# Start-up of the first feed-forward block: PE warm-up, input loading and transposition, and the schedule of the first two weight chunks

A Trainium2 kernel in Tile, reviewed for correctness before it was run.

## The reference

~~~python
import math
import jax, jax.numpy as jnp
from jax import lax
import numpy as np
D_MODEL = 1024
BATCH = 1
SEQ = 256
DEPTH = 2
HEAD_DIM = 64
N_DIFF_HEADS = 4
DIFF_QK_WIDTH = N_DIFF_HEADS * 2 * HEAD_DIM
DIFF_V_WIDTH = N_DIFF_HEADS * 2 * HEAD_DIM
N_DIL_HEADS = 8
DIL_WIDTH = N_DIL_HEADS * HEAD_DIM
MIX_WIDTH = DIFF_V_WIDTH + DIL_WIDTH
PROJ_WIDTH = 2 * DIFF_QK_WIDTH + DIFF_V_WIDTH + 3 * DIL_WIDTH
DIL_PATTERNS = ((128, 1), (512, 4), (2048, 16))
Q_BLOCK = 128
D_FF = 2816
ROPE_THETA = 10000.0
EPS = 1e-6
SUBLN_EPS = 1e-5
LAMBDA_STD = 0.1
NEG_INF = -1e30
kernel_name = 'hybrid_diffattn_dilated_macaron'
def rmsnorm(x, g, eps=EPS):
    xf = x.astype(jnp.float32)
    y = xf * lax.rsqrt(jnp.mean(xf * xf, axis=-1, keepdims=True) + eps)
    return (y * g.astype(jnp.float32)).astype(x.dtype)
def swiglu(x, w_gate, w_up, w_down):
    return (jax.nn.silu(x @ w_gate) * (x @ w_up)) @ w_down
def rope_tables(positions):
    inv = 1.0 / (ROPE_THETA ** (jnp.arange(0, HEAD_DIM, 2, dtype=jnp.float32) / HEAD_DIM))
    ang = positions.astype(jnp.float32)[:, None] * inv[None, :]
    return jnp.cos(ang), jnp.sin(ang)
def apply_rope(t, cos, sin):
    t1, t2 = jnp.split(t.astype(jnp.float32), 2, axis=-1)
    c = cos[None, :, None, :]
    s = sin[None, :, None, :]
    return jnp.concatenate([t1 * c - t2 * s, t1 * s + t2 * c], axis=-1).astype(t.dtype)
def diff_attention(q, k, v, lam):
    B, S, H, _, E = q.shape
    nb = S // Q_BLOCK
    scale = E ** -0.5
    vf = v.astype(jnp.float32)
    kpos = jnp.arange(S)
    qb = q.reshape(B, nb, Q_BLOCK, H, 2, E).transpose(1, 0, 2, 3, 4, 5)
    def one_block(args):
        qblk, b = args
        s = jnp.einsum('bqhcd,bkhcd->bhcqk', qblk, k, preferred_element_type=jnp.float32) * scale
        qpos = b * Q_BLOCK + jnp.arange(Q_BLOCK)
        causal = kpos[None, :] <= qpos[:, None]
        s = jnp.where(causal[None, None, None], s, NEG_INF)
        p = jax.nn.softmax(s, axis=-1)
        a = p[:, :, 0] - lam * p[:, :, 1]
        return jnp.einsum('bhqk,bkhe->bqhe', a, vf)
    out = lax.map(one_block, (qb, jnp.arange(nb)))
    return out.transpose(1, 0, 2, 3, 4).reshape(B, S, H, 2 * E)
def dilated_branch(q, k, v, window, dilation):
    B, S, H, E = q.shape
    n = window // dilation
    L = S // dilation
    Lp = -(-L // n) * n
    nb = Lp // n
    def to_blocks(t):
        t = t.reshape(B, L, dilation, H, E).transpose(0, 2, 1, 3, 4)
        t = jnp.pad(t, ((0, 0), (0, 0), (0, Lp - L), (0, 0), (0, 0)))
        return t.reshape(B, dilation, nb, n, H, E)
    def band(t):
        prev = jnp.pad(t, ((0, 0), (0, 0), (1, 0), (0, 0), (0, 0), (0, 0)))[:, :, :-1]
        return jnp.concatenate([prev, t], axis=3)
    qb = to_blocks(q)
    kband = band(to_blocks(k))
    vband = band(to_blocks(v)).astype(jnp.float32)
    s = jnp.einsum('brnqhe,brnkhe->brnqhk', qb, kband, preferred_element_type=jnp.float32) * (E ** -0.5)
    qi = jnp.arange(n)[:, None] + n
    ki = jnp.arange(2 * n)[None, :]
    dist = qi - ki
    in_band = (dist >= 0) & (dist <= n)
    has_prev = (jnp.arange(nb) > 0)[:, None, None] | (ki >= n)[None]
    mask = in_band[None] & has_prev
    s = jnp.where(mask[None, None, :, :, None, :], s, NEG_INF)
    m = jnp.max(s, axis=-1)
    p = jnp.exp(s - m[..., None])
    den = jnp.sum(p, axis=-1)
    o = jnp.einsum('brnqhk,brnkhe->brnqhe', p, vband) / den[..., None]
    def from_blocks(t):
        t = t.reshape(B, dilation, Lp, H, -1)[:, :, :L]
        return t.transpose(0, 2, 1, 3, 4).reshape(B, S, H, -1)
    return from_blocks(o), from_blocks(m[..., None])[..., 0], from_blocks(den[..., None])[..., 0]
def dilated_mixture(q, k, v):
    outs = [dilated_branch(q, k, v, w, d) for (w, d) in DIL_PATTERNS]
    m_all = jnp.max(jnp.stack([m for (_, m, _) in outs], axis=0), axis=0)
    wts = [den * jnp.exp(m - m_all) for (_, m, den) in outs]
    num = sum(w[..., None] * o for w, (o, _, _) in zip(wts, outs))
    return num / sum(wts)[..., None]
def mixer(h, cos, sin, w_in, w_out, lq1, lk1, lq2, lk2, subln_gain, dil_gain, lam_init):
    B, S, _ = h.shape
    proj = h @ w_in
    o1 = DIFF_QK_WIDTH
    o2 = o1 + DIFF_QK_WIDTH
    o3 = o2 + DIFF_V_WIDTH
    o4 = o3 + DIL_WIDTH
    o5 = o4 + DIL_WIDTH
    dq, dk, dv, aq, ak, av = jnp.split(proj, [o1, o2, o3, o4, o5], axis=-1)
    dq = apply_rope(dq.reshape(B, S, 2 * N_DIFF_HEADS, HEAD_DIM), cos, sin).reshape(B, S, N_DIFF_HEADS, 2, HEAD_DIM)
    dk = apply_rope(dk.reshape(B, S, 2 * N_DIFF_HEADS, HEAD_DIM), cos, sin).reshape(B, S, N_DIFF_HEADS, 2, HEAD_DIM)
    dv = dv.reshape(B, S, N_DIFF_HEADS, 2 * HEAD_DIM)
    lam = (jnp.exp(jnp.sum(lq1.astype(jnp.float32) * lk1.astype(jnp.float32)))
           - jnp.exp(jnp.sum(lq2.astype(jnp.float32) * lk2.astype(jnp.float32))) + lam_init)
    d_out = diff_attention(dq, dk, dv, lam)
    d_out = rmsnorm(d_out, subln_gain, SUBLN_EPS) * (1.0 - lam_init)
    d_out = d_out.reshape(B, S, DIFF_V_WIDTH)
    aq = apply_rope(aq.reshape(B, S, N_DIL_HEADS, HEAD_DIM), cos, sin)
    ak = apply_rope(ak.reshape(B, S, N_DIL_HEADS, HEAD_DIM), cos, sin)
    av = av.reshape(B, S, N_DIL_HEADS, HEAD_DIM)
    a_out = dilated_mixture(aq, ak, av).reshape(B, S, DIL_WIDTH)
    a_out = rmsnorm(a_out, dil_gain)
    merged = jnp.concatenate([d_out, a_out], axis=-1).astype(h.dtype)
    return merged @ w_out
def setup_inputs(seed: int = 0) -> dict:
    key = jax.random.key(seed)
    ks = jax.random.split(key, 24)
    f32 = jnp.float32
    def nrm(k, shape, scale):
        return jax.random.normal(k, shape, f32) * scale
    def gain(k, shape):
        return 1.0 + 0.02 * jax.random.normal(k, shape, f32)
    return {
        'x': jax.random.normal(ks[0], (BATCH, SEQ, D_MODEL), f32),
        'positions': jnp.arange(SEQ, dtype=jnp.int32),
        'ffn1_norm': gain(ks[1], (DEPTH, D_MODEL)),
        'ffn1_gate': nrm(ks[2], (DEPTH, D_MODEL, D_FF), D_MODEL ** -0.5),
        'ffn1_up': nrm(ks[3], (DEPTH, D_MODEL, D_FF), D_MODEL ** -0.5),
        'ffn1_down': nrm(ks[4], (DEPTH, D_FF, D_MODEL), D_FF ** -0.5),
        'mix_norm': gain(ks[5], (DEPTH, D_MODEL)),
        'w_in': nrm(ks[6], (DEPTH, D_MODEL, PROJ_WIDTH), D_MODEL ** -0.5),
        'lambda_q1': nrm(ks[7], (DEPTH, HEAD_DIM), LAMBDA_STD),
        'lambda_k1': nrm(ks[8], (DEPTH, HEAD_DIM), LAMBDA_STD),
        'lambda_q2': nrm(ks[9], (DEPTH, HEAD_DIM), LAMBDA_STD),
        'lambda_k2': nrm(ks[10], (DEPTH, HEAD_DIM), LAMBDA_STD),
        'subln_gain': gain(ks[11], (DEPTH, 2 * HEAD_DIM)),
        'dil_gain': gain(ks[12], (DEPTH, DIL_WIDTH)),
        'w_out': nrm(ks[13], (DEPTH, MIX_WIDTH, D_MODEL), MIX_WIDTH ** -0.5),
        'ffn2_norm': gain(ks[14], (DEPTH, D_MODEL)),
        'ffn2_gate': nrm(ks[15], (DEPTH, D_MODEL, D_FF), D_MODEL ** -0.5),
        'ffn2_up': nrm(ks[16], (DEPTH, D_MODEL, D_FF), D_MODEL ** -0.5),
        'ffn2_down': nrm(ks[17], (DEPTH, D_FF, D_MODEL), D_FF ** -0.5),
        'final_norm': gain(ks[18], (D_MODEL,)),
    }
def reference(x, positions, ffn1_norm, ffn1_gate, ffn1_up, ffn1_down, mix_norm, w_in,
              lambda_q1, lambda_k1, lambda_q2, lambda_k2, subln_gain, dil_gain, w_out,
              ffn2_norm, ffn2_gate, ffn2_up, ffn2_down, final_norm):
    cos, sin = rope_tables(positions)
    for l in range(DEPTH):
        lam_init = 0.8 - 0.6 * math.exp(-0.3 * l)
        x = x + 0.5 * swiglu(rmsnorm(x, ffn1_norm[l]), ffn1_gate[l], ffn1_up[l], ffn1_down[l])
        x = x + mixer(rmsnorm(x, mix_norm[l]), cos, sin, w_in[l], w_out[l],
                      lambda_q1[l], lambda_k1[l], lambda_q2[l], lambda_k2[l],
                      subln_gain[l], dil_gain[l], lam_init)
        x = x + 0.5 * swiglu(rmsnorm(x, ffn2_norm[l]), ffn2_gate[l], ffn2_up[l], ffn2_down[l])
    return rmsnorm(x, final_norm)
_drawn_inputs = setup_inputs
def setup_inputs(seed=0):
    import zlib
    import numpy as np
    out = dict(_drawn_inputs(seed))
    spreads = {}
    factors = {'ffn1_norm': 4.203,
     'lambda_q2': 5.68,
     'subln_gain': 19.28,
     'dil_gain': 16.077,
     'ffn2_norm': 6.978,
     'final_norm': 8.395}
    for name, (base, spread) in spreads.items():
        noise = np.random.default_rng([zlib.crc32(name.encode()), seed]).standard_normal(out[name].shape)
        drawn = base * np.exp(spread * noise) if base else spread * noise
        out[name] = __import__('jax').numpy.asarray(drawn.astype(out[name].dtype))
    for name, factor in factors.items():
        out[name] = (out[name] * factor).astype(out[name].dtype)
    return out
~~~

## The kernel before

This version passed the check below.

Parts that the change does not touch are left out, as marked.

~~~python
import math
from contextlib import ExitStack
import numpy as np
import concourse.bass as bass
import concourse.tile as tile
from concourse import mybir
from concourse.masks import make_identity
from concourse._compat import with_exitstack
F32 = mybir.dt.float32
F32R = mybir.dt.float32r
BF16 = mybir.dt.bfloat16
I32 = mybir.dt.int32
AF = mybir.ActivationFunctionType
ALU = mybir.AluOpType
AX = mybir.AxisListType
PSUM = bass.MemoryType.PSUM
P = 128
D = 1024
S = 256
DEPTH = 2
DFF = 2816
HD = 64
NH_DIFF = 4
NH_DIL = 8
PROJ = 3072
KD = D // P
KF = DFF // P
NT = S // P
THETA = 10000.0
EPS = 1e-6
SUBLN_EPS = 1e-5
NEG = -1e30
DIL_PATTERNS = ((128, 1), (512, 4), (2048, 16))
MAGIC = float(1.5 * 2**23)
GU = 256
ROOMS = (("A", 4), ("C", 4), ("F", 2), ("G", 1), ("H", 1), ("B", 4), ("D", 4), ("E", 2))
EARLY = "BDC"
HK = KF // 2
DOWN = [(0, 2)] + [(k, 4) for k in range(2, KF, 4)]
def _two_pi_parts():
    parts, rest = [], 2.0 * math.pi
    for n in (9, 21, 33, 45):
        c = math.floor(rest * 2.0**n) / 2.0**n
        parts.append(c)
        rest -= c
    return parts
WARM, X1, X2, X3 = 3, 3, 8, 13
CHUNKS = (("dil", "q"), ("dil", "k"), ("dif", "q"), ("dif", "k"), ("dif", "v"), ("dil", "v"))
STEPS = [(0, d, k) for k0 in (0, 4) for d in range(4) for k in (k0, k0 + 2)]
STEPS += [(c, d, k) for c in range(1, 4) for d in range(4) for k in range(0, KD, 2)]
STEPS += [(c, t, k) for c in range(4, 6) for t in range(NT) for k in range(KD)]
OUT = [(0, 0, d) for d in range(4)] + [(1, 0, d) for d in range(3)] + [(0, 1, d) for d in range(4)]
OUT += [(1, 0, 3)] + [(1, 1, d) for d in range(4)]
PLAN = {
    8: "tick",
    10: "norm",
    11: "tick tick",
    13: "tick",
    16: "table",
# ... lines 60 to 114 left out
def trunk_kernel(ctx: ExitStack, tc: tile.TileContext, a: dict, out: bass.AP):
    nc = tc.nc
    V, A, T, G = nc.vector, nc.scalar, nc.tensor, nc.gpsimd
    cpool = ctx.enter_context(tc.tile_pool(name="cpool", bufs=1))
    wpool = ctx.enter_context(tc.tile_pool(name="wpool", bufs=1))
    spool = ctx.enter_context(tc.tile_pool(name="spool", bufs=2))
    big = ctx.enter_context(tc.tile_pool(name="big", bufs=1))
    pp = ctx.enter_context(tc.tile_pool(name="pp", bufs=1, space=PSUM))
    def acc(name):
        return pp.tile([P, 512], F32, tag="acc", name=name, bufs=4)
    def trb(name):
        return pp.tile([P, 512], F32, tag="tr", name=name, bufs=2)
    def scb(name):
        return pp.tile([P, 512], F32, tag="sc", name=name, bufs=2)
    def room(tag, shape, dt, name):
        return big.tile([P, *shape], dt, tag=f"room{tag}", name=name)
    ENGINE, COPY = {"v": V, "p": G}, {"a": A.copy, "v": V.tensor_copy}
    ORDERED = {mybir.EngineType.PE, mybir.EngineType.DVE, mybir.EngineType.Activation}
    region = []
    def ordered(on):
# ... lines 135 to 137 left out
        else:
            region.pop().__exit__(None, None, None)
    norms = []
    def load_norm(i):
        norms.append(cpool.tile([2 * KD, P], F32, tag=f"norm{i}", name=f"norm{i}"))
        (nc.sync if i else nc.scalar).dma_start(
            norms[i], a[("ffn1_norm", "mix_norm", "ffn2_norm")[i]].rearrange("l (k p) -> (l k) p", p=P))
    load_norm(0)
    ident = cpool.tile([P, P], F32, tag="ident", name="ident")
    make_identity(nc, ident)
    xt = cpool.tile([P, NT, D], F32, tag="xt", name="xt")
    x = cpool.tile([P, KD, S], F32, tag="x", name="x")
    expo = cpool.tile([P, 4], F32, tag="expo", name="expo")
    V.memset(expo, -0.5)
    euler = cpool.tile([P, 2 * DEPTH], F32, tag="euler", name="euler")
    V.memset(euler, float(np.float32(math.e)))
    ones = cpool.tile([P, P], F32, tag="ones", name="ones")
    V.memset(ones, 1.0)
    A.copy(euler[:, 0:1], euler[:, 0:1])
    warm = trb("warm")
    for _ in range(WARM):
        T.matmul(warm[:, :P], ones, ones, start=True, stop=True)
    gains = cpool.tile([P, 6 * KD], F32, tag="gains", name="gains")
    stream = []
    for l in range(DEPTH):
        def ffn_w(gate, up, down, rows):
            for c in range(DFF // GU):
                for kh in range(2):
                    stream.append(("gu", (gate, up), l, c, kh))
            if rows:
                for kp in range(HK):
                    stream.append(("row", down, l, kp))
            else:
                for hf in range(2):
                    for k, n in DOWN:
                        stream.append(("half", down, l, hf, k, n))
        ffn_w("ffn1_gate", "ffn1_up", "ffn1_down", False)
        for c in (3, 4, 0, 1, 2, 5):
            for kh in range(2):
                stream.append(("col", "w_in", l, c, kh))
        for k in (0, 4):
            for hf in range(2):
                stream.append(("half", "w_out", l, hf, k, 4))
        ffn_w("ffn2_gate", "ffn2_up", "ffn2_down", l == DEPTH - 1)
    split, raws = [], []
    state = {"loaded": 0, "taken": 0, "freed": 0}
    def load(between=None):
        i = state["loaded"]
        state["loaded"] += 1
        s = stream[i]
        if 3 <= i < 3 + len(EARLY):
            raw = room(EARLY[i - 3], [2048], F32, f"raw{i}")
        else:
            raw = wpool.tile([P, 2048], F32, tag="raw", name=f"raw{i}", bufs=3)
        n = 2048
        if s[0] == "gu":
            (gate, up), l, c, kh = s[1:]
            r3 = raw.rearrange("p (k c) -> p k c", c=512)
            for k, nk in ((0, 1), (1, 1), (2, 2)) if i == 0 else ((0, 2), (2, 2)) if i == 1 else ((0, 4),):
                if between:
                    between()
                for j, w in enumerate((gate, up)):
                    nc.sync.dma_start(
                        r3[:, k:k + nk, j * GU:(j + 1) * GU],
                        a[w][l, kh * 512 + k * P:kh * 512 + (k + nk) * P, c * GU:(c + 1) * GU].rearrange(
                            "(k p) c -> p k c", p=P),
                    )
        elif s[0] == "col":
            w, l, c, kh = s[1:]
            nc.sync.dma_start(
                raw.rearrange("p (k c) -> p k c", c=512),
                a[w][l, kh * 512:(kh + 1) * 512, c * 512:(c + 1) * 512].rearrange("(k p) c -> p k c", p=P),
            )
        elif s[0] == "half":
            w, l, hf, k, nk = s[1:]
            n = nk * 512
            nc.sync.dma_start(
                raw[:, :n].rearrange("p (k c) -> p k c", c=512),
                a[w][l, k * P:(k + nk) * P, hf * 512:(hf + 1) * 512].rearrange("(k p) c -> p k c", p=P),
            )
        else:
# ... lines 219 to 222 left out
            )
        raws.extend((raw[:, h * 1024:(h + 1) * 1024], f"{i}{h}", s[0] == "col" and s[3] in (0, 1, 3, 4)) for h in range(n // 1024))
    def split_next(parts=1, low="v"):
        while not raws:
            load()
        raw, name, halves = raws.pop(0)
        hi = wpool.tile([P, 1024], F32R, tag="hi", name=f"hi{name}", bufs=8)
        lo = wpool.tile([P, 1024], F32R, tag="lo", name=f"lo{name}", bufs=8)
        split.append((hi, lo))
        out = []
        if halves:
            raw = raw.rearrange("p (h j e) -> p j h e", j=2, e=32)
            hi, lo = (v.rearrange("p (j h e) -> p j h e", j=2, e=32) for v in (hi, lo))
            out = [lambda: A.copy(hi, raw), lambda: ENGINE[low].tensor_sub(lo, raw, hi.bitcast(F32))]
            return out
        for p in range(parts):
            sl = slice(p * 1024 // parts, (p + 1) * 1024 // parts)
            out.append(lambda sl=sl: A.copy(hi[:, sl], raw[:, sl]))
            out.append(lambda sl=sl: ENGINE[low].tensor_sub(lo[:, sl], raw[:, sl], hi[:, sl].bitcast(F32)))
        return out
    total = sum(s[5] // 2 if s[0] == "half" else 2 for s in stream)
    def take(n):
        while len(split) < state["taken"] + n:
            for f in split_next():
                f()
        state["taken"] += n
        return split[state["taken"] - n:state["taken"]]
    def free(n):
        state["freed"] += n
    def tick(n, low="v"):
        got = []
        while len(got) < n and len(split) < min(state["freed"] + 8, total):
            got.append(split_next(low=low))
        return got
    def ticks(n, low="v"):
        for one in tick(n, low):
            for f in one:
                f()
# ... lines 261 to 264 left out
    def rstd_of(ss, n, eps, w, name):
        ms = spool.tile([P, 4], F32, tag="ms", name=f"ms_{name}", bufs=4)
        r = spool.tile([P, 4], F32, tag="rs", name=f"rs_{name}", bufs=4)
        V.tensor_scalar(ms[:, :w], ss[:, :w], 1.0 / n, eps, op0=ALU.mult, op1=ALU.add)
        G.tensor_tensor(r[:, :w], ms[:, :w], expo[:, :w], ALU.pow)
        return r
    def sumsq(src, n, name):
        ss = spool.tile([P, 4], F32, tag="ss", name=f"ss_{name}", bufs=4)
        junk = spool.tile([P, 512], BF16, tag="junk", name=f"junk_{name}", bufs=1)
        A.activation(junk[:, :n], src, AF.Square, accum_out=ss[:, 0:1])
        return ss
    class Normed:
        def __init__(self, gcol, name):
            self.gcol, self.name = gcol, name
            self.xs = [None] * KD
            self.r = self.row = self.sq = None
        def high(self, k, src):
            g = gains[:, self.gcol + k:self.gcol + k + 1]
            self.xs[k] = big.tile([P, 2, S], F32R, tag=f"xs{k}", name=f"xs{k}_{self.name}")
            A.activation(self.xs[k][:, 0], src, AF.Copy, scale=g)
        def low(self, k, src):
            g = gains[:, self.gcol + k:self.gcol + k + 1]
            xs = self.xs[k]
            V.scalar_tensor_tensor(xs[:, 1], src, g, xs[:, 0].bitcast(F32), op0=ALU.mult, op1=ALU.subtract)
        def square(self, k):
            if self.sq is None:
                self.sq = spool.tile([P, S], F32, tag="sq", name=f"sq_{self.name}", bufs=2)
                A.square(self.sq, x[:, k])
            else:
                one = spool.tile([P, S], F32, tag="sqk", name=f"sq{k}_{self.name}", bufs=2)
                A.square(one, x[:, k])
                G.tensor_add(self.sq, self.sq, one)
        def scale(self):
            if self.r is None:
                ps = trb(f"ssp_{self.name}")
                for t in range(NT):
                    T.matmul(ps[:, 2 * t:2 * t + 1], self.sq[:, t * P:(t + 1) * P], ones[:, 0:1], start=True, stop=True)
                self.r = rstd_of(ps.rearrange("p (t o) -> p t o", o=2)[:, 0:NT, 0], D, EPS, NT, self.name)
        def diag(self):
            self.dg = spool.tile([P, S], F32, tag="diag", name=f"diag_{self.name}", bufs=1)
            for t in range(NT):
                V.tensor_scalar(self.dg[:, t * P:(t + 1) * P], ident, self.r[:, t:t + 1], None, op0=ALU.mult)
        def scale_row(self):
            pr = trb(f"rowp_{self.name}")
            T.matmul(pr[:, :S], ones, self.dg, start=True, stop=True)
            self.row = spool.tile([P, S], F32, tag="row", name=f"row_{self.name}", bufs=2)
            A.copy(self.row, pr[:, :S])
    def mmw(ps, xs, wh, wl, start, stop, part="both"):
        def low():
            T.matmul(ps[:, :S], wl, xs[:, 0], start=False, stop=False)
        def high():
            T.matmul(ps, wh, xs.rearrange("p j s -> p (j s)"), start=start, stop=stop)
        if part != "both":
            (high if part == "high" else low)()
            return
        for f in ((high, low) if start else (low, high)):
            f()
    def half_of(ps, name):
        o = spool.tile([P, S], F32, tag="half", name=f"half_{name}", bufs=4)
        A.copy(o, ps[:, S:])
        return o
    class Hidden:
        def __init__(self, nm):
            self.nm, self.tiles, self.n = nm, [], 0
        def next(self):
            f = len(self.tiles)
            for tag, n in ROOMS:
                if f < n:
                    break
                f -= n
            if f == 0:
                self.cur = room(tag, [n, 2, S], F32R, f"h{tag}_{self.nm}")
            self.tiles.append(self.cur[:, f])
            return self.tiles[-1]
    ORDERS = {
        "whole": [(fi, j, range(KD)) for fi in range(2) for j in range(2)],
        "late": [(fi, j, range(k, k + 4)) for k in (0, 4) for fi in range(2) for j in range(2)],
        "first": [(fi, j, [k], "high") for k in range(2) for fi in range(2) for j in range(2)]
        + [(fi, j, range(2), "low") for fi in range(2) for j in range(2)]
        + [(fi, j, range(k, k + 2)) for k in range(2, KD, 2) for fi in range(2) for j in range(2)],
    }
    chores = []
    def chore(n):
        for _ in range(min(n, len(chores))):
            chores.pop(0)()
    def up(nx, nm, first, before=None, meanwhile=None):
        hid = Hidden(nm)
        after, left = [], []
        def split_h():
            if left:
                u, hb = left.pop()
                A.copy(hb[:, 0], u)
                V.tensor_sub(hb[:, 1], u, hb[:, 0].bitcast(F32))
        def finish(f, psg, psu):
            todo = tick(2)
            if todo:
                for one in todo[0]:
                    one()
            split_h()
            chore(1)
            g = spool.tile([P, S], F32, tag="g", name=f"g{f}_{nm}", bufs=2)
            u = spool.tile([P, S], F32, tag="u", name=f"u{f}_{nm}", bufs=2)
            V.tensor_add(g, psg[:, :S], half_of(psg, f"g{f}_{nm}"))
            V.tensor_add(u, psu[:, :S], half_of(psu, f"u{f}_{nm}"))
            V.tensor_mul(g, g, nx.row)
            if len(todo) > 1:
                todo[1][0]()
            A.activation(g, g, AF.Silu)
            if len(todo) > 1:
                todo[1][1]()
            V.tensor_mul(u, u, g)
            left.append((u, hid.next()))
        for c in range(DFF // GU):
            w, pss = [], {}
            for i, (fi, j, ks, *part) in enumerate(ORDERS["late" if c < 2 and first == "first" and c else "whole" if c else first]):
                f = 2 * c + fi
                if (fi, j) not in pss:
                    place = acc
                    if f == (2 if first == "first" else 3):
                        place = trb
                    elif f == (3 if first == "first" else 2) or f > 5 and f % 3 == 0:
                        place = scb
                    pss[fi, j] = place(f"{'gu'[j]}{f}_{nm}")
                if before:
                    before(len(ORDERS[first]) * c + i)
                for k in ks:
                    if len(w) <= k // 2:
                        w.extend(take(1))
                    hi, lo = w[k // 2]
                    c0 = (k % 2) * 512 + j * GU + fi * P
                    mmw(pss[fi, j], nx.xs[k], hi[:, c0:c0 + P], lo[:, c0:c0 + P], k == 0, k == KD - 1, *part)
                if ks[-1] != KD - 1:
                    if first == "late" and c == 0 and i == 3:
                        free(2)
                    continue
                if first == "late" and c == 0 and i > 3:
                    (lambda: ticks(2), nx.scale, nx.diag, lambda: None)[i - 4]()
                if c == 1 and fi == 0 and j == 0 and first != "first":
                    nx.scale_row()
                if j == 1:
                    if f == 0:
                        ticks(4)
                    after.append((f, pss[fi, 0], pss[fi, 1]))
                    if f > 1:
                        for _ in range(1 if f == 2 else 2):
                            if len(after) > 1:
                                finish(*after.pop(0))
                    if fi == 1:
                        free(2 if first == "late" and c == 0 else 4)
            if meanwhile and c in meanwhile:
                meanwhile[c]()
        finish(*after.pop(0))
        split_h()
        return hid.tiles
    def back(groups, src, nm, evac, nxt, order=None, beside=None):
        places = (acc, acc, acc, acc, scb, scb, trb, trb)
        w, accs = {}, {}
        for n, (hf, gi, d) in enumerate(order or [(h, g, d) for h in range(2) for g in range(len(groups)) for d in range(4)]):
            ks, last = groups[gi], gi == len(groups) - 1
            if d == 0:
                w[hf, gi] = take(len(ks) // 2)
            if gi == 0:
                accs[hf, d] = places[hf * 4 + d](f"{nm}{hf}{d}")
            for i, k in enumerate(ks):
                hi, lo = w[hf, gi][i // 2]
                c0 = (i % 2) * 512 + d * P
                mmw(accs[hf, d], src(k), hi[:, c0:c0 + P], lo[:, c0:c0 + P],
                    gi == 0 and i == 0, last and i == len(ks) - 1)
            if beside:
                beside(n)
            if d < 3:
                continue
            if not beside and not (last and hf):
                ticks(2)
            if last:
                chain([(hf * 4 + d, accs[hf, d]) for d in range(4)], evac, nxt)
            elif not beside:
                chore(5)
            free(len(ks) // 2)
    def chain(items, evac, nxt):
        prev = []
        for p in range(0, len(items), 2):
# ... lines 447 to 451 left out
            for dt in prev:
                nxt.high(dt, x[:, dt])
            for dt in prev:
                nxt.low(dt, x[:, dt])
        for dt in prev:
            nxt.square(dt)
    def down(hs, nx, nm, nxt):
        def evac(pair):
# ... lines 460 to 464 left out
            for o, (dt, ps) in zip(os, pair):
                V.tensor_add(x[:, dt], x[:, dt], o)
        back([range(k, k + n) for k, n in DOWN], lambda k: hs[k], f"dn{nm}", evac, nxt)
    turned = []
    def turned_back(step):
        if not turned:
            turned.append(room("D", [NT, KD, P], F32, "turned"))
        tb = turned[0]
        if step < 2:
            for k in range(4 * step, 4 * step + 4):
                V.transpose(tb[:, :, k], x[:, k].rearrange("p (t c) -> p t c", c=P))
            return
        a = step - 2
        for b in range(4):
            nc.sync.dma_start(
                xt[b * 32:(b + 1) * 32].rearrange("p t (k a j) -> p (t k) a j", a=4, j=32)[:, :, a],
                tb[a * 32:(a + 1) * 32].rearrange("p t k c -> p (t k) c")[:, :, b * 32:(b + 1) * 32])
    def last_down(hs, nx, gain):
        rh = spool.tile([P, NT], F32, tag="rh", name="rh", bufs=1)
        V.tensor_scalar(rh, nx.r[:, :NT], 0.5, None, op0=ALU.mult)
        accs = [acc(f"dn{n}_last") for n in range(4)] + [scb("dn4_last")]
        pieces = [[(accs[0], 0, 512), (accs[1], 512, 512)],
                  [(accs[2], 0, 512), (accs[3], 512, 256), (accs[4], 768, 256)]]
        for gi, kps in enumerate([(0,)] + [(k, k + 1) for k in range(1, HK, 2)]):
            w = take(2 * len(kps))
            end = kps[-1] == HK - 1
            for t in range(NT):
                tsl = slice(t * P, (t + 1) * P)
                ss = spool.tile([P, 4], F32, tag="ss", name=f"ss_fin{t}", bufs=4) if end else None
                for pi, (ps, c0, n) in enumerate(pieces[t]):
# ... lines 495 to 498 left out
                    if not end:
                        continue
                    xs = xt[:, t, c0:c0 + n]
                    V.scalar_tensor_tensor(xs, ps, rh[:, t:t + 1], xs, op0=ALU.mult, op1=ALU.add)
                    junk = spool.tile([P, 512], BF16, tag="junk", name=f"junkf{t}{pi}", bufs=1)
                    A.activation(junk[:, :n], xs, AF.Square, accum_out=ss[:, pi:pi + 1])
                    done = c0 + n == D
                    if done and t == 1:
                        V.scalar_tensor_tensor(ss[:, 3:4], ss[:, 0:1], 1.0, ss[:, 1:2], op0=ALU.mult, op1=ALU.add)
                        V.tensor_scalar(ss[:, 3:4], ss[:, 3:4], 1.0 / D, EPS, op0=ALU.mult, op1=ALU.add)
                    gn = gain[c0 // 512][:, c0 % 512:c0 % 512 + n]
                    (V if done or t else G).tensor_mul(gn if t else xs, xs, gn)
                    if not done:
                        continue
                    r = spool.tile([P, 1], F32, tag="rfin", name=f"rfin{t}", bufs=2)
                    if t == 0:
                        V.tensor_add(r, ss[:, 0:1], ss[:, 1:2])
                        V.tensor_scalar(r, r, 1.0 / D, EPS, op0=ALU.mult, op1=ALU.add)
                    else:
                        V.scalar_tensor_tensor(r, ss[:, 2:3], 1.0 / D, ss[:, 3:4], op0=ALU.mult, op1=ALU.add)
                    G.tensor_tensor(r, r, expo[:, 0:1], ALU.pow)
                    if t == 0:
                        A.activation(xt[:, t], xt[:, t], AF.Copy, scale=r)
                        nc.sync.dma_start(out[0, t * P:(t + 1) * P, :], xt[:, t])
                    else:
                        V.tensor_scalar(xt[:, t, 0:512], gain[0], r, None, op0=ALU.mult)
                        nc.sync.dma_start(out[0, t * P:(t + 1) * P, 0:512], xt[:, t, 0:512])
                        A.activation(xt[:, t, 512:], gain[1], AF.Copy, scale=r)
                        nc.scalar.dma_start(out[0, t * P:(t + 1) * P, 512:], xt[:, t, 512:])
                ticks(2)
            free(len(w))
    def later(f, *args, **kw):
        chores.append(lambda: f(*args, **kw))
    def rope_tables():
# ... lines 533 to 535 left out
        inv = cpool.tile([P, 1], F32, tag="inv", name="inv")
        nc.sync.dma_start(inv, a["inv"])
        later(V.tensor_copy, pf, pf.bitcast(I32))
        cs = [cpool.tile([P, S], F32, tag=f"cs{j}", name=f"cs{j}") for j in range(2)]
# ... lines 540 to 559 left out
    def small_of():
        lam_init = [0.8 - 0.6 * math.exp(-0.3 * l) for l in range(DEPTH)]
        d, e = (cpool.tile([P, 2, DEPTH], F32, tag=f"lam{n}", name=f"lam{n}") for n in "de")
        neg = cpool.tile([P, DEPTH], F32, tag="lamn", name="lamn")
        sg = cpool.tile([P, DEPTH], F32, tag="subg", name="subg")
# ... lines 565 to 581 left out
    def mixer(l, nx, cs, consts, nxt):
        nm = f"m{l}"
        neglam, sg = small[l]
        dg = spool.tile([P, 512], F32, tag="dilg", name=f"dilg{l}", bufs=1)
        nc.sync.dma_start(dg, a["dil_gain"][l].partition_broadcast(P))
        csr = []
        def tables():
# ... lines 589 to 591 left out
            for j in range(2):
                csr.append(spool.tile([P, 1 + j, S], F32, tag=f"csr{j}", name=f"csr{j}_{nm}", bufs=1))
# ... lines 594 to 619 left out
        def rope(c, g, adds="v"):
# ... lines 621 to 624 left out
            turn = spool.tile([P, 2, S], F32, tag="turn", name=f"turn{c}{g}_{nm}", bufs=3)
# ... lines 626 to 652 left out
        def scores(fam, t):
            nk = (t + 1) * P
            for i in range(4):
                scs[fam, t, i] = (scb if i < 2 else acc)(f"sc{fam}{t}{i}_{nm}")[:, :2 * nk].rearrange(
                    "p (g k) -> p g k", k=nk)
            q, k = qk[fam][:, 0], qk[fam][:, 1]
# ... lines 659 to 664 left out
        def expos(fam, t, i):
            nk = (t + 1) * P
            mask = consts[f"mask_{fam}"]
            if (fam, t) not in es:
                es[fam, t] = room("EB"[t], [8, nk], F32, f"ex{fam}{t}_{nm}")
                if fam == "dif":
                    dens[t] = spool.tile([P, 8], F32, tag="den", name=f"den{t}_{nm}", bufs=2)
            s3, mk = scs.pop((fam, t, i)), mask[:, (2 - t - 1) * P:]
            mx = spool.tile([P, 2], F32, tag="mx", name=f"mx{fam}{t}{i}_{nm}", bufs=4)
            for g in range(2):
# ... lines 675 to 677 left out
                A.activation(e, e, AF.Exp, bias=mx[:, g:g + 1], scale=-1.0,
                             accum_out=dens[t][:, h:h + 1] if fam == "dif" else None)
        def expo_of(fam, t, h):
            return es[fam, t][:, h]
        def differ(t):
            d3 = dens[t].rearrange("p (h j) -> p h j", j=2)
            rd = spool.tile([P, 4], F32, tag="rd", name=f"rd{t}_{nm}", bufs=2)
            V.reciprocal(rd, d3[:, :, 1])
            cf = spool.tile([P, 4], F32, tag="cf", name=f"cf{t}_{nm}", bufs=2)
# ... lines 687 to 690 left out
            de = spool.tile([P, 4], F32, tag="de", name=f"de{t}_{nm}", bufs=2)
            V.scalar_tensor_tensor(de, d3[:, :, 0], SUBLN_EPS, d3[:, :, 0], op0=ALU.mult, op1=ALU.mult)
            dens[t] = de
        def turn_p(fam, t, b, copies="a"):
            heads = range(NH_DIL) if fam == "dil" else range(0, 8, 2)
            if (fam, t) not in prs:
                prs[fam, t] = room("FC"[t], [2 * (t + 1), 512], F32, f"PTdil{t}_{nm}") if fam == "dil" else None
            o = prs[fam, t][:, b] if fam == "dil" else late(t + b)
            o = o.rearrange("p (k c) -> p k c", c=P)
            blocks = [(h, kt) for h in heads for kt in range(t + 1)][4 * b:4 * b + 4]
            tp = trb(f"trp{fam}{t}{b}_{nm}")
            for i, (h, kt) in enumerate(blocks):
                T.transpose(tp[:, i * P:(i + 1) * P], expo_of(fam, t, h)[:, kt * P:(kt + 1) * P], ident)
                PT[fam, t, h, kt] = o[:, i]
            COPY[copies](o, tp.rearrange("p (k c) -> p k c", c=P))
        def attend_dif(t):
            p3 = outs["ps", t] = scb(f"avf{t}_{nm}").rearrange("p (h e) -> p h e", e=2 * HD)
            for h in range(NH_DIFF):
                for kt in range(t + 1):
                    T.matmul(p3[:, h], PT["dif", t, 2 * h, kt], vs["dif", kt][:, h], start=kt == 0, stop=kt == t)
        def norm_dif(t):
            p3 = outs.pop(("ps", t))
            o = spool.tile([P, NH_DIFF, 2 * HD], F32, tag="mo", name=f"mof{t}_{nm}", bufs=2)
            ss, ms, r = (spool.tile([P, 4], F32, tag=n, name=f"{n}f{t}_{nm}", bufs=4) for n in ("ss", "ms", "rs"))
            A.square(o, p3)
            V.reduce_sum(ss, o, axis=AX.X)
            V.scalar_tensor_tensor(ms, ss, 1.0 / (2 * HD), dens[t], op0=ALU.mult, op1=ALU.add)
            G.tensor_tensor(r, ms, expo, ALU.pow)
            V.tensor_mul(o, p3, r.unsqueeze(2).to_broadcast([P, NH_DIFF, 2 * HD]))
            outs["dif", t] = o.rearrange("p h e -> p (h e)")
        def attend_dil(t, g):
            if g == 0:
                outs[t] = (spool.tile([P, NH_DIL, HD], F32, tag="mo", name=f"mol{t}_{nm}", bufs=2),
                           spool.tile([P, NH_DIL], F32, tag="rdl", name=f"rdl{t}_{nm}", bufs=2))
            o, rd = outs[t]
            ps = scb(f"avl{t}{g}_{nm}")
            p3 = ps.rearrange("p (h e) -> p h e", e=P)
            for i in range(4):
# ... lines 729 to 739 left out
        def merge(fam, t):
            o, gain = outs[fam, t], sg if fam == "dif" else None
            tp = trb(f"trm{fam}{t}_{nm}")
            for k in range(4):
                T.transpose(tp[:, k * P:(k + 1) * P], o[:, k * P:(k + 1) * P], ident)
# ... lines 745 to 748 left out
            mh, ml = mrg[fam][:, :, 0, tsl], mrg[fam][:, :, 1, tsl]
            if gain is None:
                A.copy(mh, t3)
                V.tensor_sub(ml, t3, mh.bitcast(F32))
            else:
                A.activation(mh, t3, AF.Copy, scale=gain[:, 0:1])
                V.scalar_tensor_tensor(ml, t3, gain[:, 0:1], mh.bitcast(F32), op0=ALU.mult, op1=ALU.subtract)
        JOBS = {"norm": nx.scale, "table": tables, "rope": rope, "score": scores, "exp": expos, "differ": differ,
                "turnp": turn_p, "value": value, "avdif": attend_dif, "avdil": attend_dil, "ndif": norm_dif,
                "ndil": norm_dil, "merge": merge, "tick": lambda low="v": ticks(1, low)}
        def beside(step):
            for job in PLAN.get(step, "").split():
                what, *args = job.split(",")
                JOBS[what](*(int(v) if v.isdigit() else v for v in args))
        for i, (c, d, k) in enumerate(STEPS):
            if d == 0 and k == 0:
                w = take(4)
            if c < 4:
# ... lines 767 to 771 left out
            beside(i)
        def evac(pair):
            os = [half_of(ps, f"w{dt}_{nm}") for dt, ps in pair]
            for dt, ps in pair:
                V.tensor_add(x[:, dt], ps[:, :S], x[:, dt])
            for o, (dt, ps) in zip(os, pair):
                V.tensor_add(x[:, dt], x[:, dt], o)
        back((range(4), range(4, 8)), lambda k: mrg["dif" if k < 4 else "dil"][:, k % 4], f"wo{nm}", evac, nxt,
             OUT, lambda i: beside(len(STEPS) + i))
    def load_x(c0, c1):
        nc.sync.dma_start(xt[:, :, c0:c1], a["x"][0, :, c0:c1].rearrange("(t p) c -> p t c", p=P))
    def turn_norm(i):
        gp = trb(f"gainp{i}")
        T.transpose(gp[:, :2 * KD], norms[i], ident[:2 * KD, :2 * KD])
        A.copy(gains[:, 2 * KD * i:2 * KD * (i + 1)], gp[:, :2 * KD])
    xs_in = [(0, 128), (128, 256), (256, 512), (512, 768), (768, 1024)]
    for _ in range(3 + len(EARLY)):
        load(lambda: xs_in and load_x(*xs_in.pop(0)))
    for i in (1, 2):
        load_norm(i)
    nx = Normed(0, "in")
    xin = {}
    def x_in(i):
        for f in {0: (lambda: x_first(),), X1: (lambda: x_turn(2),), X2: (lambda: x_turn(4),),
                  X3: (lambda: x_turn(6),), 24: (x_rest,)}.get(i, ()):
            f()
    def x_turned(k, place, n):
        ps = xin[k] = place(f"xin{k}")
        for j in range(n):
            for t in range(NT):
                T.transpose(ps[:, j * S + t * P:j * S + (t + 1) * P], xt[:, t, (k + j) * P:(k + j + 1) * P], ident)
        return ps
    x_ss = []
    def x_first():
        todo = split_next(2)
        for k in range(2):
            ps = x_turned(k, scb, 1)
            if k == 0:
                turn_norm(0)
            nx.high(k, ps[:, :S])
            todo[2 * k]()
            nx.low(k, ps[:, :S])
            todo[2 * k + 1]()
        for k in range(2):
            A.copy(x[:, k], xin[k][:, :S])
    def x_turn(k):
        ps = x_turned(k, scb if k == 6 else trb, 2)
        todo = split_next()
        for j in range(2):
            nx.high(k + j, ps[:, j * S:(j + 1) * S])
        todo[0]()
        for j in range(2):
            nx.low(k + j, ps[:, j * S:(j + 1) * S])
        todo[1]()
        if k == 2:
            x_ss.append(spool.tile([P, 4], F32, tag="ss", name="ss_in", bufs=4))
        ss = x_ss[0]
        if k < 6:
            hf = k // 4
            for t in range(NT):
                junk = spool.tile([P, 512], BF16, tag="junk", name=f"junk_in{t}{hf}", bufs=1)
                A.activation(junk, xt[:, t, hf * 512:(hf + 1) * 512], AF.Square,
                             accum_out=ss[:, 2 * hf + t:2 * hf + t + 1])
        if k == 4:
            V.tensor_add(ss[:, 0:NT], ss[:, 0:NT], ss[:, NT:])
            nx.r = rstd_of(ss, D, EPS, NT, "in")
        if k == 6:
            for q in (2, 4):
                V.tensor_copy(x[:, q:q + 2], xin[q].rearrange("p (j s) -> p j s", s=S))
            nx.diag()
            A.copy(x[:, 6:8], xin[6].rearrange("p (j s) -> p j s", s=S))
    def x_rest():
        nx.scale_row()
    cs, consts, small, gain = [], {}, [], None
    def rope_consts():
        for i in (1, 2):
            turn_norm(i)
        small.extend(small_of())
        cs.append(rope_tables())
        for name, w in (("mask_dil", 256), ("mask_dif", 256)):
            consts[name] = cpool.tile([P, w], F32, tag=name, name=name)
            nc.sync.dma_start(consts[name], a[name])
    ordered(True)
    for l in range(DEPTH):
        hs = up(nx, f"f{l}", "late" if l else "first", None if l else x_in, None if l else {2: rope_consts})
        nxt = Normed((2 + l) * KD, f"m{l}")
        down(hs, nx, f"f{l}", nxt)
        nx, nxt = nxt, Normed((4 + l) * KD, f"s{l}")
        mixer(l, nx, cs[0], consts, nxt)
        nx = nxt
        if l + 1 < DEPTH:
            hs = up(nx, f"s{l}", "late")
            nxt = Normed((l + 1) * KD, f"f{l + 1}")
            down(hs, nx, f"s{l}", nxt)
            nx = nxt
        else:
            gain = []
            for hf in range(2):
                gain.append(spool.tile([P, 512], F32, tag="gain", name=f"gain{hf}", bufs=2))
                nc.sync.dma_start(gain[hf], a["final_norm"][hf * 512:(hf + 1) * 512].partition_broadcast(P))
            hs = up(nx, f"s{l}", "late", None, {1 + i: lambda i=i: turned_back(i) for i in range(6)})
            last_down(hs, nx, gain)
    ordered(False)
_INS = ['x', 'positions', 'ffn1_norm', 'ffn1_gate', 'ffn1_up', 'ffn1_down', 'mix_norm', 'w_in', 'lambda_q1',
        'lambda_k1', 'lambda_q2', 'lambda_k2', 'subln_gain', 'dil_gain', 'w_out', 'ffn2_norm', 'ffn2_gate',
        'ffn2_up', 'ffn2_down', 'final_norm']
def _constants():
    inv = np.float32(1.0) / (np.float32(THETA) ** (np.arange(0, HD, 2, dtype=np.float32) / np.float32(HD)))
    d = np.arange(P)[:, None] + P - np.arange(2 * P)[None, :]
    mult = np.zeros((P, 2 * P), np.float32)
    for window, dilation in DIL_PATTERNS:
        mult += (d >= 0) & (d <= window) & (d % dilation == 0)
    return {
        "inv": np.tile(inv, 4)[:, None].astype(np.float32),
# ... lines 886 to 888 left out
def kernel(**inputs):
# ... lines 890 to 894 left out
    for name, arr in {**given, **_constants()}.items():
        arrays[f"in_{name}_dram"] = arr
        aps[name] = nc.dram_tensor(f"in_{name}_dram", arr.shape, mybir.dt.from_np(arr.dtype), kind="ExternalInput").ap()
    shape = given["x"].shape
    out = nc.dram_tensor("out_0_dram", shape, F32, kind="ExternalOutput").ap()
    with tile.TileContext(nc) as tc:
        trunk_kernel(tc, aps, out)
    r = _run(nc, [arrays], core_ids=[0])
    return r.results[0]["out_0_dram"]
~~~

## The change

The change reworks the kernel's opening so that TensorE is warm and supplied sooner. Ten bf16 matmuls of 512 columns replace three fp32 ones as warm-up, and the input arrives in two large DMAs ahead of the weights. Its transposes fill four PSUM banks two k-tiles at a time, and the copy into `x` and the squares are deferred. The first chunk's matmul order gains separate high and low passes for k = 2 and 3, and the row-scale broadcast moves a little later so that PE does not wait for the statistics.

~~~diff
--- before.py
+++ after.py
@@ -43,9 +43,9 @@
         c = math.floor(rest * 2.0**n) / 2.0**n
         parts.append(c)
         rest -= c
     return parts
-WARM, X1, X2, X3 = 3, 3, 8, 13
+WARM = 10
 CHUNKS = (("dil", "q"), ("dil", "k"), ("dif", "q"), ("dif", "k"), ("dif", "v"), ("dil", "v"))
 STEPS = [(0, d, k) for k0 in (0, 4) for d in range(4) for k in (k0, k0 + 2)]
 STEPS += [(c, d, k) for c in range(1, 4) for d in range(4) for k in range(0, KD, 2)]
 STEPS += [(c, t, k) for c in range(4, 6) for t in range(NT) for k in range(KD)]
@@ -153,11 +153,13 @@
     V.memset(euler, float(np.float32(math.e)))
     ones = cpool.tile([P, P], F32, tag="ones", name="ones")
     V.memset(ones, 1.0)
     A.copy(euler[:, 0:1], euler[:, 0:1])
-    warm = trb("warm")
+    busy = spool.tile([P, 512], BF16, tag="junk", name="busy", bufs=1)
+    V.memset(busy, 1.0)
+    warm = acc("warm")
     for _ in range(WARM):
-        T.matmul(warm[:, :P], ones, ones, start=True, stop=True)
+        T.matmul(warm, busy[:, :P], busy, start=True, stop=True)
     gains = cpool.tile([P, 6 * KD], F32, tag="gains", name="gains")
     stream = []
     for l in range(DEPTH):
         def ffn_w(gate, up, down, rows):
@@ -180,9 +182,9 @@
                 stream.append(("half", "w_out", l, hf, k, 4))
         ffn_w("ffn2_gate", "ffn2_up", "ffn2_down", l == DEPTH - 1)
     split, raws = [], []
     state = {"loaded": 0, "taken": 0, "freed": 0}
-    def load(between=None):
+    def load():
         i = state["loaded"]
         state["loaded"] += 1
         s = stream[i]
         if 3 <= i < 3 + len(EARLY):
@@ -193,10 +195,8 @@
         if s[0] == "gu":
             (gate, up), l, c, kh = s[1:]
             r3 = raw.rearrange("p (k c) -> p k c", c=512)
             for k, nk in ((0, 1), (1, 1), (2, 2)) if i == 0 else ((0, 2), (2, 2)) if i == 1 else ((0, 4),):
-                if between:
-                    between()
                 for j, w in enumerate((gate, up)):
                     nc.sync.dma_start(
                         r3[:, k:k + nk, j * GU:(j + 1) * GU],
                         a[w][l, kh * 512 + k * P:kh * 512 + (k + nk) * P, c * GU:(c + 1) * GU].rearrange(
@@ -340,9 +340,10 @@
         "whole": [(fi, j, range(KD)) for fi in range(2) for j in range(2)],
         "late": [(fi, j, range(k, k + 4)) for k in (0, 4) for fi in range(2) for j in range(2)],
         "first": [(fi, j, [k], "high") for k in range(2) for fi in range(2) for j in range(2)]
         + [(fi, j, range(2), "low") for fi in range(2) for j in range(2)]
-        + [(fi, j, range(k, k + 2)) for k in range(2, KD, 2) for fi in range(2) for j in range(2)],
+        + [(fi, j, range(2, 4), part) for part in ("high", "low") for fi in range(2) for j in range(2)]
+        + [(fi, j, range(k, k + 2)) for k in range(4, KD, 2) for fi in range(2) for j in range(2)],
     }
     chores = []
     def chore(n):
         for _ in range(min(n, len(chores))):
@@ -398,9 +399,9 @@
                         free(2)
                     continue
                 if first == "late" and c == 0 and i > 3:
                     (lambda: ticks(2), nx.scale, nx.diag, lambda: None)[i - 4]()
-                if c == 1 and fi == 0 and j == 0 and first != "first":
+                if c == 1 and fi == 0 and j == 1 and first != "first":
                     nx.scale_row()
                 if j == 1:
                     if f == 0:
                         ticks(4)
@@ -780,67 +781,59 @@
              OUT, lambda i: beside(len(STEPS) + i))
     def load_x(c0, c1):
         nc.sync.dma_start(xt[:, :, c0:c1], a["x"][0, :, c0:c1].rearrange("(t p) c -> p t c", p=P))
     def turn_norm(i):
-        gp = trb(f"gainp{i}")
+        gp = (trb if i else acc)(f"gainp{i}")
         T.transpose(gp[:, :2 * KD], norms[i], ident[:2 * KD, :2 * KD])
         A.copy(gains[:, 2 * KD * i:2 * KD * (i + 1)], gp[:, :2 * KD])
-    xs_in = [(0, 128), (128, 256), (256, 512), (512, 768), (768, 1024)]
+    for c in range(0, D, 512):
+        load_x(c, c + 512)
     for _ in range(3 + len(EARLY)):
-        load(lambda: xs_in and load_x(*xs_in.pop(0)))
+        load()
     for i in (1, 2):
         load_norm(i)
     nx = Normed(0, "in")
     xin = {}
     def x_in(i):
-        for f in {0: (lambda: x_first(),), X1: (lambda: x_turn(2),), X2: (lambda: x_turn(4),),
-                  X3: (lambda: x_turn(6),), 24: (x_rest,)}.get(i, ()):
-            f()
-    def x_turned(k, place, n):
-        ps = xin[k] = place(f"xin{k}")
-        for j in range(n):
+        {0: x_first, 4: lambda: x_turned(4), 8: lambda: (x_turned(6), x_parts(4), x_parts(6)), 20: x_kept,
+         22: lambda: x_square(0), 24: lambda: x_square(1), 30: x_rest}.get(i, lambda: None)()
+    def x_turned(k):
+        ps = xin[k] = (trb, trb, scb, scb)[k // 2](f"xin{k}")
+        for j in range(2):
             for t in range(NT):
                 T.transpose(ps[:, j * S + t * P:j * S + (t + 1) * P], xt[:, t, (k + j) * P:(k + j + 1) * P], ident)
-        return ps
-    x_ss = []
-    def x_first():
-        todo = split_next(2)
-        for k in range(2):
-            ps = x_turned(k, scb, 1)
-            if k == 0:
-                turn_norm(0)
-            nx.high(k, ps[:, :S])
-            todo[2 * k]()
-            nx.low(k, ps[:, :S])
-            todo[2 * k + 1]()
-        for k in range(2):
-            A.copy(x[:, k], xin[k][:, :S])
-    def x_turn(k):
-        ps = x_turned(k, scb if k == 6 else trb, 2)
-        todo = split_next()
+    def x_parts(k, parts=1):
+        ps, todo = xin[k], split_next(parts)
         for j in range(2):
             nx.high(k + j, ps[:, j * S:(j + 1) * S])
-        todo[0]()
+        for f in todo[::2]:
+            f()
         for j in range(2):
             nx.low(k + j, ps[:, j * S:(j + 1) * S])
-        todo[1]()
-        if k == 2:
+        for f in todo[1::2]:
+            f()
+    def x_first():
+        turn_norm(0)
+        x_turned(0)
+        x_turned(2)
+        x_parts(0, 2)
+        x_parts(2)
+    def x_kept():
+        for k in range(0, KD, 2):
+            (V.tensor_copy if k % 4 else A.copy)(x[:, k:k + 2], xin[k].rearrange("p (j s) -> p j s", s=S))
+    x_ss = []
+    def x_square(hf):
+        if hf == 0:
             x_ss.append(spool.tile([P, 4], F32, tag="ss", name="ss_in", bufs=4))
         ss = x_ss[0]
-        if k < 6:
-            hf = k // 4
-            for t in range(NT):
-                junk = spool.tile([P, 512], BF16, tag="junk", name=f"junk_in{t}{hf}", bufs=1)
-                A.activation(junk, xt[:, t, hf * 512:(hf + 1) * 512], AF.Square,
-                             accum_out=ss[:, 2 * hf + t:2 * hf + t + 1])
-        if k == 4:
+        for t in range(NT):
+            junk = spool.tile([P, 512], BF16, tag="junk", name=f"junk_in{t}{hf}", bufs=1)
+            A.activation(junk, xt[:, t, hf * 512:(hf + 1) * 512], AF.Square,
+                         accum_out=ss[:, 2 * hf + t:2 * hf + t + 1])
+        if hf:
             V.tensor_add(ss[:, 0:NT], ss[:, 0:NT], ss[:, NT:])
             nx.r = rstd_of(ss, D, EPS, NT, "in")
-        if k == 6:
-            for q in (2, 4):
-                V.tensor_copy(x[:, q:q + 2], xin[q].rearrange("p (j s) -> p j s", s=S))
             nx.diag()
-            A.copy(x[:, 6:8], xin[6].rearrange("p (j s) -> p j s", s=S))
     def x_rest():
         nx.scale_row()
     cs, consts, small, gain = [], {}, [], None
     def rope_consts():
~~~

## The check

The check is the build for the chip, then a run in the instruction-level simulator with its race detector on. The run must end, and the outputs must be finite and agree with the reference within bounds. The ways it can end:

A. it passes
B. a data race: two accesses to the same memory (SBUF, PSUM or DRAM) that nothing orders, a PSUM bank conflict among them
C. a semaphore race: a wait that different increments can meet, or an increment or clear that is not ordered with a wait and can change what the wait sees
D. deadlock or hang: instructions wait on each other for ever, whether the build finds the cycle, the simulator stops, or the run times out
E. NaN or inf turns up in an output or on the way
F. wrong values: finite, but they differ from the reference by more than the check allows
G. a read of memory that was never written or still holds another tile's data, or an access out of bounds
H. the build refuses the kernel: no space, an operand or instruction that the hardware rules do not allow, or a check of the builder such as low-precision accumulation
I. the chip stops the program with an error

## The review, before the run

**Step numbers.** `before` receives `len(ORDERS[first]) * c + i`. The new `"first"` list has 8 high steps, 4 low steps, 8 steps for `range(2, 4)`, and 8 for k = 4 and 6. That makes 28 steps, against 24 before. The hooks at 0, 4, 8, 20, 22 and 24 therefore fall in chunk 0. Hook 30 falls in chunk 1 at i = 2.

**PSUM `tr` (2 banks), the place that deserves the least trust.**
- In chunk 0, `xin[0]` and `xin[2]` take both banks. `x_kept` reads them at step 20, and both are then released.
- Chunk 1 uses the `"late"` order: g2, u2, g3, u3 over k = 0..3, then the same four over k = 4..7.
- With `first == "first"`, `f == 2` selects `place = trb`. Step 28 writes g2 into one `tr` bank and step 29 writes u2 into the other. Both are half-accumulated.
- Step 30 runs `x_rest`, that is `nx.scale_row()`, whose `pr = trb(...)` needs a third `tr` bank. Its matmul must wait until g2 or u2 is released.
- Those banks are released only after their k = 4..7 matmuls at i = 4 and 5 and the reads in `finish(2, ...)`. The matmuls follow the `pr` matmul in PE program order, which the `ordered(True)` region appears to hold.
- Reordering PE would not help. `finish(0)` and `finish(1)` both need `nx.row` in `V.tensor_mul(g, g, nx.row)`, and their two `g` tiles fill `bufs=2`. `finish(2)` then has no `g` slot until the row exists.
- The cycle is: row matmul, a `tr` bank, finish of f = 2, a `g` slot, the row.

The old hook at 24 was chunk 1, i = 0. There `tile()` for g2 had been called but nothing had been written to it, so `pr` took a bank first. g2 took the other, and u2 waited only for the ACT copy of the row.

**Later blocks.** The move to `j == 1` under `first != "first"` is safe. There g2 and u2 use `scb`, and g3 and u3 have not yet been written to `tr`. The row also comes before `finish(0)`.

**PSUM `acc` (4 banks).** The tiles in order are warm, gainp0, g0, u0, g1, u1. g1 reuses warm's bank after PE's own matmuls. u1 reuses gainp0's bank after `A.copy(gains...)`, which precedes every `nx.high` on ACT. This is safe.

**PSUM `sc`.** `xin[4]` and `xin[6]` hold both banks until step 20. g3 is first written at step 30. This is safe.

**Warm-up.** `busy` is fully written by memset, and its `junk` slot is freed before `x_square` needs it. bf16 operands into fp32 PSUM with N = 512 fill one bank. The result is unused.

**Weights.** `x_first` splits pieces 0 and 1, and step 8 splits pieces 2 and 3. `take(1)` finds each in time, and eight hi/lo slots suffice.

**Accumulation flags.** Only the k = 0 high matmul has `start=True`, and it covers all 512 columns. The low passes then accumulate onto the first 256. `stop` stays at k = 7 in a "both" call. This is safe.

**Reads and numerics.** `ss` columns 0–3 are all written before the add. `xt` is fully loaded by the two DMAs. `x` is complete at step 20, before `down`. The arithmetic is unchanged apart from the order of sums.

**Races.** Tile generates the semaphores, and the new code adds no manual synchronisation.

Chances: A 4%, B 1%, C 1%, D 90%, E 0.5%, F 1%, G 1%, H 1%, I 0.5%.

Forecast: D.

## The result

The version deadlocked.

~~~text
DeadlockException: Deadlock detected!
Tile rowp_in_321 (needed by I-322, InstMatmult from kernel.py::309) is waiting for a slot of tag 'tr' of pool 'pp' (bufs=2); all of that tag's slots are held by g2_f0_302, u2_f0_311.
Tile raw9_662 (needed by I-663, InstDMACopy from kernel.py::200) is waiting for a slot of tag 'raw' of pool 'wpool' (bufs=3); all of that tag's slots are held by raw6_462, raw7_520, raw8_603.
Tile dilg1_7139 (needed by I-7140, InstDMACopy from kernel.py::587) is waiting for a slot of tag 'dilg' of pool 'spool' (bufs=1); all of that tag's slots are held by dilg0_2129.
If the tiles on a line above must be live at the same time, raise bufs= for their tag or give some of them another tag.
  line 893, in kernel: with tile.TileContext(nc) as tc:
~~~

## The repair

A later version passed the same check. Against the failing version:

~~~diff
--- before.py
+++ after.py
@@ -298,20 +298,20 @@
             if self.r is None:
                 ps = trb(f"ssp_{self.name}")
                 for t in range(NT):
                     T.matmul(ps[:, 2 * t:2 * t + 1], self.sq[:, t * P:(t + 1) * P], ones[:, 0:1], start=True, stop=True)
                 self.r = rstd_of(ps.rearrange("p (t o) -> p t o", o=2)[:, 0:NT, 0], D, EPS, NT, self.name)
         def diag(self):
             self.dg = spool.tile([P, S], F32, tag="diag", name=f"diag_{self.name}", bufs=1)
             for t in range(NT):
                 V.tensor_scalar(self.dg[:, t * P:(t + 1) * P], ident, self.r[:, t:t + 1], None, op0=ALU.mult)
-        def scale_row(self):
-            pr = trb(f"rowp_{self.name}")
+        def scale_row(self, place=trb):
+            pr = place(f"rowp_{self.name}")
             T.matmul(pr[:, :S], ones, self.dg, start=True, stop=True)
             self.row = spool.tile([P, S], F32, tag="row", name=f"row_{self.name}", bufs=2)
             A.copy(self.row, pr[:, :S])
     def mmw(ps, xs, wh, wl, start, stop, part="both"):
         def low():
             T.matmul(ps[:, :S], wl, xs[:, 0], start=False, stop=False)
         def high():
             T.matmul(ps, wh, xs.rearrange("p j s -> p (j s)"), start=start, stop=stop)
         if part != "both":
@@ -788,20 +788,20 @@
     for c in range(0, D, 512):
         load_x(c, c + 512)
     for _ in range(3 + len(EARLY)):
         load()
     for i in (1, 2):
         load_norm(i)
     nx = Normed(0, "in")
     xin = {}
     def x_in(i):
-        {0: x_first, 4: lambda: x_turned(4), 8: lambda: (x_turned(6), x_parts(4), x_parts(6)), 20: x_kept,
-         22: lambda: x_square(0), 24: lambda: x_square(1), 30: x_rest}.get(i, lambda: None)()
+        {0: x_first, 4: lambda: x_turned(4), 8: lambda: (x_turned(6), x_parts(4), x_parts(6)), 18: lambda: x_square(0),
+         20: lambda: x_square(1), 22: x_kept, 26: nx.diag, 29: lambda: nx.scale_row(scb)}.get(i, lambda: None)()
     def x_turned(k):
         ps = xin[k] = (trb, trb, scb, scb)[k // 2](f"xin{k}")
         for j in range(2):
             for t in range(NT):
                 T.transpose(ps[:, j * S + t * P:j * S + (t + 1) * P], xt[:, t, (k + j) * P:(k + j + 1) * P], ident)
     def x_parts(k, parts=1):
         ps, todo = xin[k], split_next(parts)
         for j in range(2):
             nx.high(k + j, ps[:, j * S:(j + 1) * S])
@@ -826,21 +826,18 @@
             x_ss.append(spool.tile([P, 4], F32, tag="ss", name="ss_in", bufs=4))
         ss = x_ss[0]
         for t in range(NT):
             junk = spool.tile([P, 512], BF16, tag="junk", name=f"junk_in{t}{hf}", bufs=1)
             A.activation(junk, xt[:, t, hf * 512:(hf + 1) * 512], AF.Square,
                          accum_out=ss[:, 2 * hf + t:2 * hf + t + 1])
         if hf:
             V.tensor_add(ss[:, 0:NT], ss[:, 0:NT], ss[:, NT:])
             nx.r = rstd_of(ss, D, EPS, NT, "in")
-            nx.diag()
-    def x_rest():
-        nx.scale_row()
     cs, consts, small, gain = [], {}, [], None
     def rope_consts():
         for i in (1, 2):
             turn_norm(i)
         small.extend(small_of())
         cs.append(rope_tables())
         for name, w in (("mask_dil", 256), ("mask_dif", 256)):
             consts[name] = cpool.tile([P, w], F32, tag=name, name=name)
             nc.sync.dma_start(consts[name], a[name])
~~~

## Which parts matter

Each of these was run through the same check:

- only the part of the repair at lines 307 to 308 (from `def scale_row(self):`) of the failing version: deadlocked, as before
- the repair without its part at lines 835 to 837 (from `nx.diag()`) of the failing version: passed the check

## Why

**The fault.** The rewritten `x_in` runs `30: x_rest`, which calls `nx.scale_row()`. That method takes its bank with `pr = trb(...)`, and tag `tr` has only two banks.

**Which step 30 is.** `up` calls `before(len(ORDERS[first]) * c + i)`. The new `"first"` list holds 8 + 4 + 8 + 8 = 28 entries, so step 30 is chunk 1, i = 2. Chunk 1 uses the `"late"` order:

1. Step 28 (i = 0): g2 goes to `trb`, because `f == (2 if first == "first" else 3)`. Its k = 0..3 matmuls follow.
2. Step 29 (i = 1): u2 goes to the other `tr` bank, and its k = 0..3 matmuls follow.
3. Step 30 (i = 2): the hook runs before g3's matmuls, and the row matmul asks for a third `tr` bank.

The holders thus stand before the waiter in code order. The tool prints exactly this: `rowp_in_321`, needed by the matmul at line 309, waits for tag `tr`, held by `g2_f0_302` and `u2_f0_311`.

**Why the holders never leave.** g2 and u2 still need their k = 4..7 matmuls (i = 4 and 5), and then the reads in `finish(2, ...)`. The matmuls stand behind the row matmul in the code, and `ORDERED` lists PE. `finish(2)` also stands behind `finish(0)` and `finish(1)`, whose `V.tensor_mul(g, g, nx.row)` needs the row and whose two `g` tiles fill `bufs=2`. The row waits for a bank, and the bank waits for the row.

The old list had 24 entries, so hook 24 was chunk 1, i = 0, before any write to g2. The row therefore took a bank first.

**The other two lines of the message.** `raw9` waits for a slot held by `raw6`, `raw7` and `raw8`, and `dilg1` waits for `dilg0`. They are best read as followers, since the work that would release those holders stands behind the stall. The repair leaves both tags alone and passes.

**What the repair does.** The decisive part is the new `x_in` table together with the `place` argument. `29: lambda: nx.scale_row(scb)` puts the row in tag `sc`. Both `sc` banks are free once `x_kept` (now step 22) has read `xin[4]` and `xin[6]`. The row takes one and g3 takes the other at step 30. For its bank u3 waits for `A.copy(self.row, pr[:, :S])`, which needs neither g3 nor u3. This removes the cycle and is a cure.

**What the runs decide.**
- The `place=trb` argument alone deadlocks as before, because no caller passes `scb`.
- The repair without lines 835 to 837 passes. Removing the `nx.diag()` call and `x_rest` there is therefore cleanup. In that run `diag` is called twice.

**What stays open.** No run separates the move from 30 to 29 from the change of tag. By the slot rule either might do alone. At step 29 u2 is not yet written, so the row could still take the second `tr` bank; at step 30 g3 is not yet written, so the row could still take an `sc` bank. Both are not run. Moving `x_square`, `x_kept` and `diag` to steps 18, 20, 22 and 26 does not look needed for the cycle, but that was not run separately either.

## On a chip

The build raised `DeadlockException` on leaving `tile.TileContext`, so no program reached a chip. The code describes a real circular wait; if it were emitted as semaphore waits it would hang, since the Trainium skill's page "Debugging Trainium Hangs" lists an unsatisfiable set of waits as a cause of kernel hangs. That was not run on a chip.

## The review in hindsight

The review was right, in both the letter and the mechanism. The deciding step was to recount the `"first"` list: "That makes 28 steps, against 24 before." From that it placed hook 30 at chunk 1, i = 2, and laid the first writes to tag `tr` in code order: g2 at 28, u2 at 29, the row at 30. The tool names the same waiter and the same two holders.

Two further steps made the forecast firm. It did not rest on PE order alone, which it marked with "appears to hold"; the body of `ordered` is partly left out. It closed the other way out through `nx.row` and the two `g` slots. It also explained why the old hook at 24 worked, using the rule that a slot is taken at the first write and not at the `tile()` call. No real flaw shows.

## What to carry to other kernels

When a step list grows, recompute every hook keyed to a step number, and write down which tiles of each tag are already written at that step. In a two-slot tag, a short-lived tile without which the holders cannot be released must be first written before both slots hold half-finished accumulators, or it must live in another tag. A new placement argument whose default is the old place changes nothing until a caller passes another: here that part alone deadlocked as before. When a deadlock report lists several waiting tiles, look for the one that closes a cycle before raising any `bufs`.
